# A change to a kernel

A Trainium2 kernel in raw Bass. Each change is traced through the code before it is run; then its result is given, and at the end why.

## The inputs

From the reference program:

~~~python
D_MODEL = 1024
BATCH = 1
SEQ = 512
DEPTH = 1
GRID_W = 64
CTX_LEN = 256
N_FOURIER_GROUPS = 4
FOURIER_GROUP_DIM = 128
FOURIER_WIDTH = N_FOURIER_GROUPS * FOURIER_GROUP_DIM
DN_HEADS = 8
DN_HEAD_DIM = 128
DN_WIDTH = DN_HEADS * DN_HEAD_DIM
DN_CONV = 3
DN_CHUNK = 64
N_DIR = 2
N_BRANCH = 2
D_FF = 2816
FFN_CONV = 3
NORM_EPS = 1e-6
L2_EPS = 1e-6
OFF_F = 0
OFF_Q = OFF_F + FOURIER_WIDTH
OFF_K = OFF_Q + DN_WIDTH
OFF_V = OFF_K + DN_WIDTH
OFF_Z = OFF_V + DN_WIDTH
OFF_B = OFF_Z + DN_WIDTH
OFF_A = OFF_B + N_DIR * DN_HEADS
OFF_G = OFF_A + N_DIR * DN_HEADS
IN_WIDTH = OFF_G + N_BRANCH * D_MODEL
DEPTH_2 = 2
HEAD_DIM = 64
N_HEADS = D_MODEL // HEAD_DIM
INNER = N_HEADS * HEAD_DIM
ROT_DIM = HEAD_DIM // 4
ROPE_THETA = 500000.0
DSWA_GROUPS = ((128, 1), (512, 4), (2048, 16))
N_GROUPS = len(DSWA_GROUPS)
BLOCK = 128
N_MIXERS = 2
EPS = 1e-6
FOX_IN = 4 * INNER + N_HEADS
DSW_IN = 3 * N_GROUPS * INNER + INNER
_drawn_inputs = setup_inputs
def setup_inputs(seed=0):
    out = dict(first_inputs(seed))
    for name, value in second_inputs(seed + 1).items():
        if name != "x":
            out[name + "_2"] = value
    return out
def setup_inputs(seed=0):
    import zlib
    import numpy as np
    out = dict(_drawn_inputs(seed))
    spreads = {}
    factors = {'ctx': 4.86,
     'c_ctx': 8.0,
     'b_ada': 3.541,
     'norm_pre_mix': 6.587,
     'norm_post_mix': 8.0,
     'norm_pre_ffn': 7.285,
     'norm_post_ffn': 8.0,
     'dn_norm': 8.0,
     'norm_g_2': 8.0,
     'fox_q_norm_2': 8.0,
     'fox_k_norm_2': 8.0,
     'dsw_q_norm_2': 8.0,
     'dsw_k_norm_2': 8.0}
    for name, (base, spread) in spreads.items():
        noise = np.random.default_rng([zlib.crc32(name.encode()), seed]).standard_normal(out[name].shape)
        drawn = base * np.exp(spread * noise) if base else spread * noise
        out[name] = __import__('jax').numpy.asarray(drawn.astype(out[name].dtype))
    for name, factor in factors.items():
        out[name] = (out[name] * factor).astype(out[name].dtype)
    return out
~~~

## The kernel

This version passes the check below. Parts that the changes do not touch are left out, as marked.

~~~python
import math
from contextlib import ExitStack, contextmanager
import concourse.bass as bass
import numpy as np
from concourse import mybir
F32 = mybir.dt.float32
F32R = mybir.dt.float32r
I32 = mybir.dt.int32
ALU = mybir.AluOpType
ACT = mybir.ActivationFunctionType
AX = mybir.AxisListType.X
P = 128
SEQ, CTX, DM = 512, 256, 1024
TX, TC, TT = SEQ // P, CTX // P, (SEQ + CTX) // P
KT = DM // P
# ... lines 16 to 20 left out
NA, DA = 16, 64
NG = 3
# ... lines 23 to 31 left out
def constants():
# ... lines 33 to 61 left out
    hs = np.zeros((NA, NA // 2, P))
# ... lines 63 to 70 left out
def build(nc, d, out, dbg=None, upto=99, inject=None):
    es = ExitStack()
    nsem = [0]
    def sem(name):
        return es.enter_context(nc.semaphore(name))
    def sb(stack, name, shape, dt=F32):
        t = stack.enter_context(nc.sbuf_tensor(name, shape, dt))
        place[t.name] = nc.sbuf_base - 4 * int(np.prod(shape[1:]))
        return t
# ... lines 80 to 89 left out
    def rounded(t):
        if t.name not in aliases:
            aliases[t.name] = nc.alloc_sbuf_tensor_at(t.name + "_r", list(t.shape), F32R, offset=place[t.name])
        return aliases[t.name]
    class Link:
        def __init__(self, eng, s, start=0, turn=None, per=0):
            self.eng, self.s, self.n, self.turn, self.per, self.start = eng, s, start, turn, per, start
        def __call__(self, ins):
            ins.then_inc(self.s, 1)
            self.n += 1
            v = self.n if self.turn is None else self.turn * self.per + self.n
            self.eng.wait_ge(self.s, v)
        def end(self):
            assert self.turn is None or self.n - self.start == self.per, (self.n, self.start, self.per)
    class Ring:
        def __init__(self, buf):
            self.bufs, self.bufrs = [buf[:, j] for j in range(2)], [rounded(buf)[:, j] for j in range(2)]
            self.left = False
            self.ready = [sem(f"slab_ready{j}") for j in range(3)]
            self.used = [sem(f"slab_used{j}") for j in range(3)]
# ... lines 110 to 112 left out
        def load(self, sp, slot, src, turn=0):
            o = self.view(slot, src.shape)
            sp.wait_ge(self.used[slot], turn + (self.n[slot] + 1))
# ... lines 116 to 124 left out
        def wait(self, pe, slot, turn=0):
            pe.wait_ge(self.ready[slot], turn * 16 + 16 * (self.n[slot] + 1))
        def passed(self, a, b):
            self.n = [self.n[0] + a, self.n[1] + b]
        def start_split(self, plan, slots, loads0, loads1):
# ... lines 130 to 132 left out
            self.rounded = [sem(f"slab_rounded{j}") for j in range(3)]
            self.split_done = [sem(f"slab_split{j}") for j in range(3)]
        def where(self, q):
            return self.at[self.base + q]
        def uses(self, q):
            j, n = self.where(q)
            return self.used[j], self.n[j] + n + 2
        def load_split(self, sp, q):
            if self.base + q < len(self.plan):
                j, n = self.where(q)
                src = self.plan[self.base + q]
                if self.n[j] + n + 1 > 0:
                    sp.wait_ge(self.used[j], self.n[j] + n + 1)
                dst, half = self.view(j, src.shape), src.shape[1] // 2
                for e in range(2):
                    part = (slice(None), e) if len(src.shape) == 4 else (slice(None), slice(e * half, (e + 1) * half))
                    sp.dma_start(dst[part], src[part]).then_inc(self.ready[j], 16)
# ... lines 150 to 158 left out
        def split(self, dve, q, turn=0, per=0, size=2048, own=None):
# ... lines 160 to 162 left out
            t = turn * (per // 2) if per else 0
            raw, low, hi = self.bufs[j][:, 0:size], self.bufrs[j][:, 0:size], self.bufrs[j][:, 2048:2048 + size]
            dve.wait_ge(self.ready[j], t * 32 + (16 * self.ready0[j] + 32 * (n + 1)))
            nc.vector.tensor_copy(hi, raw).then_inc(self.rounded[j], 1)
            dve.wait_ge(self.rounded[j], t + (n + 1))
            c = own or size
            nc.vector.tensor_tensor(low[:, 0:c], raw[:, 0:c], hi[:, 0:c].bitcast(F32), ALU.subtract).then_inc(self.split_done[j], 1)
        def finish_split(self, dve):
            if self.left:
                self.split(dve, 1)
            self.left = False
        def passed_split(self, n, left=False):
            self.base += n
            self.left = left
        def wait_split(self, pe, q, turn=0, per=0):
            j, n = self.where(q)
            pe.wait_ge(self.split_done[j], (turn * (per // 2) if per else 0) + (n + 1))
    def product3(o, w, a, start, stop):
# ... lines 181 to 187 stand in the diff
            j, _ = ring.where(q + half)
            for m in range(4):
                if half == 0 and before is not None:
                    before(m)
                for k in range(nk // 2):
                    kk = half * (nk // 2) + k
# ... lines 194 to 202 stand in the diff
        return (lambda slab, m, k, kk: [x[:, k, m * P:(m + 1) * P] for x in slab]), (lambda slab, m, k, kk: [x[:, kk, 0:SEQ] for x in act])
    def tm(act, tokens=None):
        tokens = tokens or (lambda x, kk, t: x[:, kk, t * P:(t + 1) * P])
        return (lambda slab, m, k, kk: [tokens(x, kk, m) for x in act]), (lambda slab, m, k, kk: [x[:, k, :] for x in slab])
    with es:
        bank = [es.enter_context(nc.psum_tensor(f"bank{i}", [P, 512], F32)) for i in range(8)]
        sq = sb(es, "squares", [P, 6, P])
        ident, m_le, m_gt, m_ge, m_lt, m_ones = (sq[:, i, :] for i in range(6))
        col = sb(es, "columns", [P, 97])
# ... lines 212 to 215 left out
        gtrow = sb(es, "gate_rows", [P, 2, DM])
        att = sb(es, "attention_masks", [P, 3, P])
        half = sb(es, "minus_half", [P, P])
        small = sb(es, "small_constants", [P, 4, 16])
        xt = sb(es, "x_tm", [P, TX, DM])
        ring = Ring(sb(es, "slab_ring", [P, 2, 4096]))
        s_mm, s_ev, s_st = sem("product_done"), sem("evacuated"), sem("staged")
# ... lines 223 to 225 left out
        def k_halves(w, c, nk=KT):
            w = w.rearrange("(k p) n -> p k n", p=P)
            return [w[:, h * nk // 2:(h + 1) * nk // 2, c:c + 512] for h in range(2)]
        def both(w, c, nk=KT):
            return k_halves(w, c, nk) + k_halves(w, c + 512, nk)
# ... lines 231 to 239 left out
        plan_dsw = both(d["dsw_w_in_2"][0], 3 * NG * DM) + both(d["dsw_w_out_2"][0], 0)
        def split_all(dve, s, hi, x, lo, base=0):
            nc.vector.tensor_copy(hi, x).then_inc(s, 1)
            dve.wait_ge(s, base + 1)
            nc.vector.tensor_tensor(lo, x, hi.bitcast(F32), ALU.subtract).then_inc(s, 1)
# ... lines 245 to 247 left out
        s_ld, s_lc = sem("x_loaded"), sem("ctx_loaded")
# ... lines 249 to 254 left out
        def head_piece(sp, j, h, done):
            src = win[:, :, bass.ds(h * P + PIECE_AT[j], P)]
            sp.dma_start(ring.view(0, [P, 4, KT, P])[:, j], src).then_inc(done, 16)
        def front():
            with ExitStack() as ph:
# ... lines 260 to 268 left out
                s_ra, s_row, s_tr, s_col, s_cs, s_ss, s_rs, s_xn, s_tp, s_rw, s_re, s_rt, s_mod, s_out = map(sem, (
                    "front_rows_a front_rows front_columns_turned front_columns_stored front_c_ready front_sums front_rstd "
                    "front_normed front_turned front_rows_product front_rows_stored front_rows_turned front_mod_chain front_scaled").split())
                s_ev = [sem("front_stored_act"), sem("front_stored_dve")]
                s_w = [sem(f"front_ada_slab{j}") for j in range(4)]
                s_set, s_fold = sem("front_memsets"), sem("front_fold_rows")
# ... lines 275 to 283 left out
                with nc.Block() as block:
                    @block.sync
                    def _(sp):
# ... lines 287 to 293 left out
                        sp.dma_start(xt[:], d["x"][0].rearrange("(t p) n -> p t n", p=P)).then_inc(s_ld, 16)
# ... lines 295 to 298 left out
                        for j in range(2):
                            sp.sem_inc(ring.used[j], 1)
# ... lines 301 to 361 left out
                    def _(pe):
# ... lines 363 to 369 left out
                        def turn(n):
# ... lines 371 to 455 left out
                    def _(pool):
                        pool.wait_ge(s_ss, z["ss"] + nb)
                        nc.gpsimd.tensor_scalar(ss[:, 1, :], ss[:, 0, :], 1.0 / DM, EPS, ALU.mult, ALU.add).then_inc(s_rs, 1)
                        pool.wait_ge(s_rs, z["rs"] + 1)
                        nc.gpsimd.tensor_tensor(ss[:, 2, :], ss[:, 1, :], half[:, 0:nb], ALU.pow).then_inc(s_rs, 1)
# ... lines 461 to 500 left out
        def post_norm(part, ph, name, xin=None, junk=None):
# ... lines 502 to 530 left out
        def first_mixer():
# ... lines 532 to 542 left out
            with ExitStack() as ph:
# ... lines 544 to 557 left out
                D = sb(ph, "decay_units", [P, 12, P])
                DT = sb(ph, "decay_units_t", [P, 8, P])
# ... lines 560 to 567 left out
                S = sb(ph, "state", [P, 2, 2, P])
# ... lines 569 to 610 left out
                WB, AB, CB, HB, XB = (5, 0, 4), (4, 5, 0), (6, 3, 7), (6, 4), (5, 0)
# ... lines 612 to 617 left out
                with nc.Block() as block:
# ... lines 619 to 648 left out
                    def _(pe):
# ... lines 650 to 673 left out
                        def turn(h, more):
# ... lines 675 to 865 left out
                    def _(act):
                        def fill(h, ahead, piece):
                            n = ("q", "ctx", "k", "v").index(piece)
                            ev["projected"].wait(act, h, n + 1, ahead)
                            for j, cols, bk, o in PIECES[piece]:
                                dst = SEQ + 3 if piece == "ctx" else 1
# ... lines 872 to 882 left out
                        def turn(h, more):
# ... lines 884 to 889 left out
                            for n, b in enumerate((5, 6, 4, 0, 5)):
# ... lines 891 to 893 left out
                                dst = D[:, 4 * n:4 * n + 4, :] if n < 3 else DT[:, 4 * n - 12:4 * n - 8, :]
# ... lines 895 to 1032 left out
                    def _(dve):
# ... lines 1034 to 1051 left out
                        def turn(h, more):
# ... lines 1053 to 1112 left out
                            for s, cd in enumerate(STEPS):
# ... lines 1114 to 1130 left out
                                if s >= 2:
# ... lines 1132 to 1135 left out
                                    for dr, c in enumerate(cd):
                                        src = ob[:, dr * P:(dr + 1) * P]
                                        dst = oacc[:, c, :]
# ... lines 1139 to 1204 left out
            with ExitStack() as ph:
# ... lines 1206 to 1213 left out
                hh = sb(ph, "h_high", [P, KT, SEQ])
# ... lines 1215 to 1222 left out
                with nc.Block() as block:
# ... lines 1224 to 1235 left out
                    def _(pe):
# ... lines 1237 to 1255 left out
                        with pe.Fori(0, 2) as i:
                            for n, (src, nk) in enumerate((((hhr, hTr), KT), ((hhr, hTr), KT), ((fTr, for_), 4), ((ohr, oTr), KT))):
                                def before(m):
# ... lines 1259 to 1269 left out
                                slab_products(pe, ring, 2 + 2 * n, bank[4 * (n % 2):4 * (n % 2) + 4], *fm(src), m_pr, i * 16 + (4 * n + 4),
                                              nk=nk, turn=i, per=8, before=before)
# ... lines 1272 to 1295 left out
                    def _(pool):
                        post_pool(pool)
# ... lines 1298 to 1346 left out
                def _(sp):
                    s_inj = sem("inject")
                    sp.wait_ge(s_ld, 16)
                    sp.dma_start(xt[:], d["inject"].rearrange("(t p) n -> p t n", p=P)).then_inc(s_inj, 16)
                    sp.wait_ge(s_inj, 16)
                    plan = (plan_ffn if upto == 6 else []) + (plan_fox if upto in (6, 7) else []) + plan_dsw
                    nf = len(plan_ffn) if upto == 6 else 0
                    ring.start_split(plan, [q % 3 for q in range(nf)] + [q % 2 for q in range(len(plan) - nf)], ring.n[0], ring.n[1])
                    for q in range(2):
                        ring.load_split(sp, q)
                @block.vector
                def _(dve):
                    for q in range(2):
                        ring.split(dve, q)
        def ffn():
            with ExitStack() as fs:
# ... lines 1363 to 1365 left out
                OWN, NS = 1024, FT // 2
# ... lines 1367 to 1377 left out
                with nc.Block() as block:
                    @block.sync
                    def _(sp):
                        for q in range(2, FT + NS):
                            ring.load_split(sp, q)
# ... lines 1383 to 1423 left out
                    def _(pool):
                        def rest(e):
                            j, n = ring.where(e)
                            raw, low, hi = ring.bufs[j][:, OWN:2048], ring.bufrs[j][:, OWN:2048], ring.bufrs[j][:, 2048 + OWN:4096]
# ... lines 1428 to 1469 left out
                    def _(dve):
                        def gate(f):
                            dve.wait_ge(f_s, f + 1)
                            dve.wait_ge(*ring.uses(f))
                            nc.vector.tensor_tensor(gT[:, f, :], gT[:, f, :], bank[4 + f % 4][:], ALU.mult).then_inc(f_g, 1)
# ... lines 1475 to 1498 left out
        def out_project(name, oT_, hi, ahead=True):
# ... lines 1500 to 1502 left out
                def _(sp):
                    for q in range(2, 6 if ahead else 4):
                        ring.load_split(sp, q)
                @block.tensor
                def _(pe):
                    for j in range(2):
                        slab_products(pe, ring, 2 * j, bank[j:8:2], *tm((rounded(hi), rounded(oT_))), o_p, 4 * j + 4)
# ... lines 1510 to 1525 left out
        def fox_heads(slabs, slabsr, load_pair, w_sems, h, gs, oh, gcol, ncT):
            w_ld, w_hi, w_lo = w_sems
            N, NC = KT, TX + 1
            JOBS = ((0, 1), (2,), (3,))
            blocks = [(sum(u + 1 for u in range(us[0])), sum(u + 1 for u in range(us[-1] + 1))) for us in JOBS]
            nunits = [2 * len(us) for us in JOBS]
            before = lambda n, j: 8 * n + sum(nunits[:j])
            crep = gtrow[:].rearrange("p b (a n) -> p b a n", a=2)
            with ExitStack() as ph:
                sem = ph.enter_context(local_sems())
# ... lines 1536 to 1547 left out
                with nc.Block() as block:
                    @block.sync
                    def _(sp):
                        for n in range(2, N):
                            sp.wait_ge(f_p, NC * (n - 1))
                            load_pair(sp, n)
                        sp.wait_ge(f_p, NC * (N - 1))
                        for q in range(2):
                            ring.load_split(sp, q)
# ... lines 1557 to 1657 left out
                    def _(act):
                        def high(n, half):
                            j = 2 * (n % 2) + half
                            act.wait_ge(w_ld[j], 64 * (n // 2 + 1))
                            nc.scalar.copy(slabsr[:, j, 2048:4096], slabs[:, j, 0:2048]).then_inc(w_hi[j], 1)
# ... lines 1663 to 1746 left out
                    def _(pool):
                        for n in range(N):
                            pool.wait_ge(f_sm, n + 1)
                            nc.gpsimd.tensor_tensor(ss[:, 1, :], ss[:, 0, :], small[:, 3, :], ALU.add).then_inc(f_rs, 1)
                            pool.wait_ge(f_rs, 2 * n + 1)
                            nc.gpsimd.tensor_tensor(ss[:, 2, :], ss[:, 1, :], half[:, 0:16], ALU.pow).then_inc(f_rs, 1)
                    @block.vector
                    def _(dve):
                        def low(n, half):
                            j = 2 * (n % 2) + half
                            dve.wait_ge(w_hi[j], n // 2 + 1)
                            nc.vector.tensor_tensor(slabsr[:, j, 0:2048], slabs[:, j, 0:2048], slabsr[:, j, 2048:4096].bitcast(F32),
                                                    ALU.subtract).then_inc(w_lo[j], 1)
# ... lines 1760 to 1782 left out
                        def store_out(n):
# ... lines 1784 to 1789 left out
                            nc.vector.tensor_tensor(rounded(gs)[:, n, :], gs[:, n, :], rounded(oh)[:, n, :].bitcast(F32), ALU.subtract).then_inc(f_sp, 1)
# ... lines 1791 to 1793 left out
                        def norm(n):
                            dve.wait_ge(f_rs, 2 * n + 2)
                            xu = qk[:, n % 2].rearrange("p t (u n) -> p (t u) n", n=DA)
                            nc.vector.tensor_tensor(xu, xu, ss[:, 2, :].unsqueeze(2).broadcast_to([P, 16, DA]), ALU.mult).then_inc(f_n, 1)
# ... lines 1798 to 1822 left out
        def fox():
            fw = d["fox_w_in_2"][0].rearrange("(k p) n -> p k n", p=P)
            with ExitStack() as fs:
                sem = fs.enter_context(local_sems())
                room = sb(fs, "fox_slab_room", [P, 2, 4096])
# ... lines 1828 to 1830 left out
                gs = sb(fs, "fox_gate_fm", [P, KT, SEQ])
# ... lines 1832 to 1834 left out
                hh = sb(fs, "fox_h_high", [P, KT, SEQ])
                gcol = sb(fs, "fox_gains", [P, 2])
                w_qkvg = fw[:, :, 0:4 * DM].rearrange("p k (i n) -> p k i n", i=4)
                w_ld, w_hi, w_lo = ([sem(f"fox_slab_{x}{j}") for j in range(4)] for x in ("loaded", "high", "low"))
                def load_pair(sp, n):
                    for half in range(2):
                        j = 2 * (n % 2) + half
                        dst = slabs[:, j, 0:2048].rearrange("p (k i n) -> p k i n", k=4, i=4)
                        for x in range(4):
                            sp.dma_start(dst[:, :, x], w_qkvg[:, 4 * half:4 * half + 4, x, n * P:(n + 1) * P]).then_inc(w_ld[j], 16)
                with ExitStack() as ph:
# ... lines 1846 to 1848 left out
                    with nc.Block() as block:
                        @block.sync
                        def _(sp):
                            sp.dma_start(wf[:], fw[:, :, 4 * DM:4 * DM + NA]).then_inc(s_hc, 16)
                            sp.dma_start(bf[:], d["fox_b_f_2"].broadcast_to([P, NA])).then_inc(s_hc, 16)
                            for a in range(2):
                                for i, g in enumerate(("fox_q_norm_2", "fox_k_norm_2")):
                                    sp.dma_start(gcol[DA * a:DA * a + DA, i:i + 1], d[g].rearrange("a n -> n a")).then_inc(s_hc, 16)
                            for n in range(2):
                                load_pair(sp, n)
                            sp.wait_ge(s_hc, 16 * 6)
                    o, n = ROWS_A["g2"]
                    norm_stage("fox", [(xt, 0, col[:, o:o + KT], None)], h)
                    g_mm, g_d, g_a, g_s = sem("forget_products"), sem("forget_dve_chain"), sem("forget_act"), sem("fox_h_split")
                    with nc.Block() as block:
                        @block.tensor
                        def _(pe):
                            for b in range(TX):
                                for k in range(KT):
                                    last = nc.tensor.matmul(bank[0][:, NA * b:NA * b + NA], h[:, k, b * P:(b + 1) * P], wf[:, k, :], start=(k == 0), stop=(k == KT - 1))
                            last.then_inc(g_mm, 1)
                            pe.wait_ge(g_d, 10)
                            for b in range(TX):
                                for s in range(b + 1):
                                    last = nc.tensor.matmul(bank[1][0:NA, b * P:(b + 1) * P], t[:, 5, s, :], m_le if s == b else m_ones, start=(s == 0), stop=(s == b))
                            last.then_inc(g_mm, 1)
                        @block.vector
                        def _(dve):
                            link = Link(dve, g_d)
                            dve.wait_ge(g_mm, 1)
                            f = bank[0][:, 0:TX * NA].rearrange("p (b n) -> p b n", n=NA)
                            link(nc.vector.tensor_scalar(gcol[:, 1:2], gcol[:, 1:2], float(DA) ** 0.5, None, ALU.mult))
                            link(nc.vector.tensor_tensor(t[:, 0], f, bf[:].unsqueeze(1).broadcast_to([P, TX, NA]), ALU.add))
# ... lines 1882 to 1886 left out
                            link(nc.vector.tensor_tensor(t[:, 1], t[:, 3], t[:, 1], ALU.subtract))
                            link(nc.vector.tensor_tensor(t[:, 1], t[:, 4], t[:, 1], ALU.add))
                            link(nc.vector.tensor_scalar(t[:, 0], t[:, 0], 0.0, None, ALU.min))
                            link(nc.vector.tensor_tensor(t[:, 5], t[:, 0], t[:, 1], ALU.subtract))
                            split_all(dve, g_s, rounded(hh)[:], h[:], rounded(h)[:])
                        @block.scalar
                        def _(act):
                            act.wait_ge(g_d, 4)
                            nc.scalar.activation(t[:, 3], t[:, 2], ACT.Exp).then_inc(g_a, 1)
                            act.wait_ge(g_a, 1)
                            nc.scalar.activation(t[:, 4], t[:, 3], ACT.Ln, bias=1.0).then_inc(g_a, 1)
                            act.wait_ge(g_mm, 2)
                            nc.scalar.mul(ncT[:], bank[1][0:NA, :], -1.0).then_inc(g_a, 1)
                fox_heads(slabs, slabsr, load_pair, (w_ld, w_hi, w_lo), (rounded(hh), rounded(h)), gs, oh, gcol, ncT)
                out_project("fox", gs, oh, ahead=False)
        if upto != 8:
            fox()
# ... lines 1904 to 1930 stand in the diff
            UNITS = lambda g: BAND if g == 0 else BLOCKS
            JOBS = lambda g: ((0, 1), (2, 3)) if g == 0 else ((0, 1, 2, 3),)
            nj = [len(JOBS(g)) for g, i in PAIRS]
            job0 = [sum(nj[:n]) for n in range(N + 1)]
            before = lambda n, j: 2 * sum(len(js) for js in JOBS(PAIRS[n][0])[:j]) + 8 * n
            first = lambda g, u: sum(x[4] for x in UNITS(g)[:u])
            with ExitStack() as ph:
                sem = ph.enter_context(local_sems())
                qk = sb(ph, "dsw_qk_tm", [P, 2, TX, 256])
                v = sb(ph, "dsw_v_tm", [P, 3, TX, P])
                sqb = gtrow[:, 0].rearrange("p (t n) -> p t n", t=TX)
# ... lines 1942 to 1947 left out
                f_order = [sem("dsw_high_reordered"), sem("dsw_low_reordered")]
# ... lines 1949 to 1955 left out
                f_p, f_raw, f_sq, f_sm, f_rs, f_ch, f_n, f_t, f_st, f_s, f_mx, f_ex, f_pt, f_ps, f_o, f_os = (sem("dsw_" + x) for x in (
                    "chunk_projected chunk_stored squared sums rstd norm_chain normed turned fm_stored scores_ready max_ready probs_ready "
                    "probs_turned probs_stored out_products out_stored").split())
                def tokens(x, k, n, t):
                    return x[:, k + 1 if n < FIRST else k, t * P:(t + 1) * P]
                with nc.Block() as block:
                    @block.sync
                    def _(sp):
                        for n in range(2, N):
                            sp.wait_ge(f_p, 4 * (n - 1))
                            load_pair(sp, n)
                        for q in range(2):
                            sp.wait_ge(f_p, 4 * (N - 1 + ring.where(q)[0]))
                            ring.load_split(sp, q)
                    @block.tensor
                    def _(pe):
# ... lines 1972 to 1986 left out
                        def scores(n, j):
                            g = PAIRS[n][0]
                            pe.wait_ge(f_st, 2 * n + 2)
                            if before(n, j):
                                pe.wait_ge(f_mx, before(n, j))
                            us = JOBS(g)[j]
                            for u in us:
                                q, _b, _c, k0, nk = UNITS(g)[u]
# ... lines 1995 to 2000 left out
                        def turn_probs(n, j):
                            g = PAIRS[n][0]
                            pe.wait_ge(f_ex, before(n, j) + 2 * len(JOBS(g)[j]))
# ... lines 2004 to 2011 left out
                        def outputs(n, j):
# ... lines 2013 to 2016 left out
                            for u in JOBS(g)[j]:
                                q, _b, _c, k0, nk = UNITS(g)[u]
# ... lines 2019 to 2061 left out
                    def _(act):
                        def high(n, half):
                            j = 2 * (n % 2) + half
                            act.wait_ge(w_ld[j], 48 * (n // 2 + 1))
                            nc.scalar.copy(slabsr[:, j, 1536:3072], slabs[:, j, 0:1536]).then_inc(w_hi[j], 1)
# ... lines 2067 to 2080 left out
                        def exps(n, j):
                            g, i = PAIRS[n]
                            m = before(n, j)
                            for u in JOBS(g)[j]:
                                q, _b, _c, k0, nk = UNITS(g)[u]
# ... lines 2086 to 2138 left out
                    def _(pool):
                        for n in range(N):
                            pool.wait_ge(f_sm, n + 1)
                            nc.gpsimd.tensor_tensor(ss[:, 1, :], ss[:, 0, :], small[:, 3, :], ALU.add).then_inc(f_rs, 1)
                            pool.wait_ge(f_rs, 2 * n + 1)
                            nc.gpsimd.tensor_tensor(ss[:, 2, :], ss[:, 1, :], half[:, 0:16], ALU.pow).then_inc(f_rs, 1)
                    @block.vector
                    def _(dve):
                        link = Link(dve, f_ch)
                        def low(n, half):
                            j = 2 * (n % 2) + half
                            dve.wait_ge(w_hi[j], n // 2 + 1)
                            nc.vector.tensor_tensor(slabsr[:, j, 0:1536], slabs[:, j, 0:1536], slabsr[:, j, 1536:3072].bitcast(F32),
                                                    ALU.subtract).then_inc(w_lo[j], 1)
                        def maxima(n, j):
# ... lines 2154 to 2158 left out
                            for u in us:
                                q, _b, _c, k0, nk = UNITS(g)[u]
# ... lines 2161 to 2219 left out
        def dsw():
# ... lines 2221 to 2225 left out
            with ExitStack() as fs:
                sem = fs.enter_context(local_sems())
                room = sb(fs, "dsw_slab_room", [P, 4096])
# ... lines 2229 to 2231 left out
                O = sb(fs, "dsw_out_fm", [P, NG, KT, SEQ])
                h = sb(fs, "dsw_h_fm", [P, KT + 1, SEQ])
                hh = sb(fs, "dsw_h_high", [P, KT + 1, SEQ])
                stats = sb(fs, "dsw_stats", [P, NG, 2, NA, TX])
                gains = sb(fs, "dsw_gains", [P, NG, 2, 2, DA])
                cs = sb(fs, "rope_cos_sin", [P, 2, 2 * TX, 8])
                PAIRS = [(g, i) for g in range(NG) for i in range(KT)]
                w_qkv = d["dsw_w_in_2"][0][:, 0:3 * NG * DM].rearrange("(k p) (i g n) -> p k i g n", p=P, i=3, g=NG)
                w_ld, w_hi, w_lo = ([sem(f"dsw_slab_{x}{j}") for j in range(4)] for x in ("loaded", "high", "low"))
                def load_pair(sp, n):
                    g, i = PAIRS[n]
                    for half in range(2):
                        j = 2 * (n % 2) + half
                        dst = slabs[:, j, 0:1536].rearrange("p (k i n) -> p k i n", k=4, i=3)
                        for x in range(3):
                            sp.dma_start(dst[:, :, x], w_qkv[:, 4 * half:4 * half + 4, x, g, i * P:(i + 1) * P]).then_inc(w_ld[j], 16)
                with ExitStack() as ph:
# ... lines 2249 to 2251 left out
                    r_l, r_d, r_a = sem("rope_loads"), sem("rope_setup_chain"), sem("rope_tables")
                    with nc.Block() as block:
                        @block.sync
                        def _(sp):
# ... lines 2256 to 2259 left out
                            for i, g in enumerate(("dsw_q_norm_2", "dsw_k_norm_2")):
                                for a in range(2):
                                    sp.dma_start(gains[:, :, i, a, :], d[g].broadcast_to([P, NG, DA])).then_inc(r_l, 16)
# ... lines 2263 to 2265 left out
                        def _(dve):
                            link = Link(dve, r_d)
# ... lines 2268 to 2270 left out
                            link(nc.vector.tensor_tensor(t[:, 1], t[:, 0, :, 0:1].broadcast_to([P, 2 * TX, 8]), inv[:].unsqueeze(1).broadcast_to([P, 2 * TX, 8]), ALU.mult))
# ... lines 2272 to 2279 left out
                            link(nc.vector.tensor_scalar(t[:, 4], t[:, 4], TOP, -TOP, ALU.min, ALU.max))
                        @block.scalar
                        def _(act):
                            act.wait_ge(r_d, 13)
                            nc.scalar.activation(cs[:, 0], t[:, 4], ACT.Sin).then_inc(r_a, 1)
                            nc.scalar.activation(cs[:, 1], t[:, 3], ACT.Sin).then_inc(r_a, 1)
                o, n = ROWS_A["g2"]
                norm_stage("dsw", [(xt, 0, col[:, o + KT:o + 2 * KT], None)], h, hi=hh, at=1)
                dsw_heads(slabs, slabsr, load_pair, PAIRS, (w_ld, w_hi, w_lo), (rounded(hh), rounded(h)), O, stats, gains, cs)
# ... lines 2289 to 2382 stand in the diff
        "positions_2", "norm_g_2", "fox_w_in_2", "fox_b_f_2", "fox_q_norm_2", "fox_k_norm_2", "fox_w_out_2",
        "dsw_w_in_2", "dsw_q_norm_2", "dsw_k_norm_2", "dsw_w_out_2"]
def kernel(**inputs):
    import concourse.bacc as bacc
    from concourse.bass_utils import run_bass_kernel_spmd
    nc = bacc.Bacc("TRN2", target_bir_lowering=False, num_devices=1)
    arrays, d = {}, {}
    for name, a in [(n, inputs[n]) for n in _INS] + list(constants().items()):
# ... lines 2391 to 2398 left out
~~~

## The check

Each version is built for the chip and then run in the instruction-level simulator with its race detector on. The run must end, and the outputs must be finite and agree with the reference within bounds. A version can fail by a data race, a semaphore race, a deadlock, NaN or inf, wrong values, a read of memory that it has not written, or a refusal by the build. The simulator fills memory that was never written with NaN and refuses most reads of bytes that still belong to an earlier tile.

## Change 1, to the kernel above

~~~diff
--- before.py
+++ after.py
@@ -181,7 +181,7 @@
         for n, (i, j) in enumerate(((0, 0), (0, 1), (1, 0))):
             last = nc.tensor.matmul(o, w[i], a[j], start=start and n == 0, stop=stop and n == 2)
         return last
-    def slab_products(pe, ring, q, outs, w_of, a_of, done, value, nk=8, turn=0, per=0, before=None):
+    def slab_products(pe, ring, q, outs, w_of, a_of, done, value, nk=8, turn=0, per=0, before=None, after=None):
         for half in range(2):
             ring.wait_split(pe, q + half, turn, per)
             slab = ring.halves(q + half, [P, nk // 2, 512])
@@ -194,9 +194,11 @@
                     last = product3(outs[m][:], w_of(slab, m, k, kk), a_of(slab, m, k, kk), half == 0 and k == 0, half == 1 and k == nk // 2 - 1)
                 if half == 1:
                     last.then_inc(done, 1)
-            if half == 0:
-                last.then_inc(ring.used[j], 1)
-            else:
+                elif m == 3:
+                    last.then_inc(ring.used[j], 1)
+                if after is not None:
+                    after(half, m)
+            if half == 1:
                 pe.wait_ge(done, value)
                 pe.sem_inc(ring.used[j], 1)
     def fm(act):
@@ -1904,27 +1906,6 @@
         if upto == 7:
             dbg("x3", xt[:])
             return
-        def gate_project(name, h, dst):
-            p, s = sem(name + "_gate_products"), sem(name + "_gate_stored")
-            with nc.Block() as block:
-                @block.sync
-                def _(sp):
-                    for q in range(2, 6):
-                        ring.load_split(sp, q)
-                @block.tensor
-                def _(pe):
-                    for j in range(2):
-                        slab_products(pe, ring, 2 * j, bank[4 * j:4 * j + 4], *fm(h), p, 4 * j + 4)
-                @block.vector
-                def _(dve):
-                    for q in range(2, 5):
-                        ring.split(dve, q)
-                @block.scalar
-                def _(act):
-                    for m in range(8):
-                        act.wait_ge(p, m + 1)
-                        nc.scalar.activation(dst[:, m, :].rearrange("p (n s) -> p s n", s=4), bank[m][:].rearrange("p (s n) -> p s n", s=4), ACT.Silu).then_inc(s, 1)
-            ring.passed_split(4, left=True)
         def dsw_heads(slabs, slabsr, load_pair, PAIRS, w_sems, h, O, stats, gains, cs):
             w_ld, w_hi, w_lo = w_sems
             N = len(PAIRS)
@@ -2289,94 +2270,174 @@
                 ph = fs.enter_context(ExitStack())
                 gs = sb(ph, "dsw_gate_fm", [P, KT, SEQ])
                 wrk = sb(ph, "dsw_weighted", [P, 2 * NG, SEQ])
-                gate_project("dsw", (rounded(hh), rounded(h)), gs)
-                with ExitStack() as ph:
-                    lse = sb(ph, "dsw_lse", [P, 2, NG, TX, NA])
-                    lns = sb(ph, "dsw_ln_sums", [P, NG, NA, TX])
-                    lt = gtrow[0:NA].rearrange("p a n -> p (a n)").rearrange("p (g n) -> p g n", g=NG + 1)
-                    rden = sb(ph, "dsw_weight_sum_inverse", [NA, SEQ])[:]
-                    hs = sb(ph, "head_to_rows", [NA, NA // 2, P])
-                    w = wrk[:].rearrange("p (b g) n -> p b g n", b=2)
-                    c_s, c_l, c_a, c_d, c_t, c_e, c_r, c_m, c_o = map(sem, (
-                        "combine_split combine_loads combine_ln combine_dve combine_turned combine_act combine_rep combine_scaled combine_out").split())
-                    with nc.Block() as block:
-                        @block.sync
-                        def _(sp):
-                            sp.dma_start(hs[:], d["k_hs"]).then_inc(c_l, 16)
-                        @block.scalar
-                        def _(act):
-                            nc.scalar.activation(lns[:], stats[:, :, 1], ACT.Ln).then_inc(c_a, 1)
+                lse = sb(ph, "dsw_lse", [P, 2, NG, TX, NA])
+                lns = sb(ph, "dsw_ln_sums", [P, NG, NA, TX])
+                lt = gtrow[0:NA].rearrange("p a n -> p (a n)").rearrange("p (g n) -> p g n", g=NG + 1)
+                rden = sb(ph, "dsw_weight_sum_inverse", [NA, SEQ])[:]
+                hs = sb(ph, "head_to_rows", [NA, NA // 2, P])
+                hsr = rounded(hs)
+                ltr = rounded(room)[0:NA, 0:2 * NG * SEQ].rearrange("p (a g n) -> p a g n", a=2, g=NG)
+                w = wrk[:].rearrange("p (b g) n -> p b g n", b=2)
+                oc, ocl, och = O[:, 0], rounded(O)[:, 0], rounded(O)[:, 1]
+                e_g, e_s, e_hi, e_p, e_a, e_st = map(sem, (
+                    "end_gate_products end_gate_stored end_slab_high end_out_products end_residual_added out_stored").split())
+                c_l, c_h, c_a, c_d, c_t, c_r, c_m, c_o, c_hi, c_lo = map(sem, (
+                    "combine_loads combine_heads_rounded combine_act combine_dve combine_turned combine_rep combine_scaled combine_out "
+                    "combine_high combine_low").split())
+                GB = [[bank[b] for b in (1, 3, 5, 7)], [bank[b] for b in (0, 2, 4, 6)]]
+                TB = [[bank[b] for b in (0, 2, 4)], [bank[b] for b in (6, 0, 2)]]
+                CB = [bank[b] for b in (1, 3, 5)]
+                out_rows = out[0].rearrange("(t p) n -> p t n", p=P)
+                with nc.Block() as block:
+                    @block.sync
+                    def _(sp):
+                        sp.dma_start(hs[:], d["k_hs"]).then_inc(c_l, 16)
+                        for q in range(2, 8):
+                            ring.load_split(sp, q)
+                        for j in range(2):
+                            c = slice(512 * j, 512 * j + 512)
+                            for t in range(TX):
+                                sp.wait_ge(e_a, 4 * j + t + 1)
+                                sp.dma_start(out_rows[:, t, c], xt[:, t, c]).then_inc(e_st, 16)
+                        sp.wait_ge(e_st, 16 * 8)
+                    @block.tensor
+                    def _(pe):
+                        def turn_lse(x):
                             for g in range(NG):
-                                act.wait_ge(c_t, g + 1)
-                                if g == 0:
-                                    nc.scalar.copy(lt[:, g, :], bank[g][0:NA, :]).then_inc(c_a, 1)
-                                else:
-                                    nc.scalar.copy(lt[:, g, :].rearrange("p (n s) -> p s n", s=4), bank[g][0:NA, :].rearrange("p (s n) -> p s n", s=4)).then_inc(c_a, 1)
-                            act.wait_ge(c_d, 7)
-                            nc.scalar.activation(lt[:, 0:NG, :], lt[:, 0:NG, :], ACT.Exp).then_inc(c_a, 1)
-                        @block.tensor
-                        def _(pe):
-                            pe.wait_ge(c_d, 2)
-                            for x in range(2):
-                                for g in range(NG):
-                                    for b in range(TX):
-                                        last = nc.tensor.transpose(bank[NG * x + g][0:NA, b * P:(b + 1) * P], lse[:, x, g, b, :], ident)
-                                    last.then_inc(c_t, 1)
-                            pe.wait_ge(c_l, 16)
-                            pe.wait_ge(c_d, 14)
-                            for m in range(KT):
-                                for g in range(NG):
-                                    if m >= 2:
-                                        pe.wait_ge(c_m, NG * (m - 2) + g + 1)
-                                    nc.tensor.matmul(bank[3 * (m % 2) + g][:], hs[:, m, :], lt[:, g, :], start=True, stop=True).then_inc(c_r, 1)
-                        @block.vector
-                        def _(dve):
-                            link = Link(dve, c_d)
-                            dve.wait_ge(c_a, 1)
-                            link(nc.vector.tensor_tensor(lse[:, 0].rearrange("p g t h -> p g h t"), lns[:], stats[:, :, 0], ALU.subtract))
-                            link(nc.vector.reciprocal(lse[:, 1].rearrange("p g t h -> p g h t"), stats[:, :, 1]))
-                            dve.wait_ge(c_a, 4)
-                            link(nc.vector.tensor_tensor(lt[:, 3, :], lt[:, 0, :], lt[:, 1, :], ALU.max))
-                            link(nc.vector.tensor_tensor(lt[:, 3, :], lt[:, 3, :], lt[:, 2, :], ALU.max))
+                                if x and g:
+                                    pe.wait_ge(c_a, g + 1)
+                                for b in range(TX):
+                                    last = nc.tensor.transpose(TB[x][g][0:NA, b * P:(b + 1) * P], lse[:, x, g, b, :], ident)
+                                last.then_inc(c_t, 1)
+                        def rep_weights(m):
                             for g in range(NG):
-                                link(nc.vector.tensor_tensor(lt[:, g, :], lt[:, g, :], lt[:, 3, :], ALU.subtract))
-                            dve.wait_ge(c_a, 5)
-                            link(nc.vector.tensor_tensor(lt[:, 3, :], lt[:, 0, :], lt[:, 1, :], ALU.add))
-                            link(nc.vector.tensor_tensor(lt[:, 3, :], lt[:, 3, :], lt[:, 2, :], ALU.add))
-                            link(nc.vector.reciprocal(rden, lt[:, 3, :]))
-                            dve.wait_ge(c_t, 2 * NG)
+                                if m:
+                                    pe.wait_ge(c_m, NG * (m - 1) + g + 1)
+                                elif g == 0:
+                                    pe.wait_ge(c_h, 1)
+                                    pe.wait_ge(c_d, 16)
+                                    pe.wait_ge(e_s, 4)
+                                for a in range(2):
+                                    last = nc.tensor.matmul(CB[g][:], hsr[:, m, :], ltr[:, a, g, :], start=(a == 0), stop=(a == 1))
+                                last.then_inc(c_r, 1)
+                        def after_gate(half, m):
+                            if (half, m) == (1, 0):
+                                pe.wait_ge(c_d, 2)
+                                turn_lse(0)
+                            if (half, m) == (1, 2):
+                                turn_lse(1)
+                        def before_gate(m):
+                            if m == 0:
+                                pe.wait_ge(c_d, 13)
+                        def weights_in_gate(half, m):
+                            if (half, m) in ((0, 3), (1, 1), (1, 3)):
+                                rep_weights(((0, 3), (1, 1), (1, 3)).index((half, m)))
+                        def before_out(m):
+                            if m == 0:
+                                pe.wait_ge(e_s, 8)
+                                pe.wait_ge(c_lo, 4)
+                        def weights_in_out(half, m):
+                            if half == 0 and m % 2:
+                                rep_weights(5 + m // 2)
+                            if (half, m) == (0, 3):
+                                rep_weights(7)
+                                pe.wait_ge(c_lo, 8)
+                        slab_products(pe, ring, 0, GB[0], *fm((rounded(hh), rounded(h))), e_g, 4, after=after_gate)
+                        slab_products(pe, ring, 2, GB[1], *fm((rounded(hh), rounded(h))), e_g, 8, before=before_gate, after=weights_in_gate)
+                        for m in (3, 4):
+                            rep_weights(m)
+                        slab_products(pe, ring, 4, GB[1], *tm((och, ocl)), e_p, 4, before=before_out, after=weights_in_out)
+                        slab_products(pe, ring, 6, GB[0], *tm((och, ocl)), e_p, 8, before=lambda m: pe.wait_ge(c_m, NG * KT) if m == 0 else None)
+                    @block.scalar
+                    def _(act):
+                        def gate(m):
+                            act.wait_ge(e_g, m + 1)
+                            nc.scalar.activation(gs[:, m, :].rearrange("p (n s) -> p s n", s=4), GB[m // 4][m % 4][:].rearrange("p (s n) -> p s n", s=4),
+                                                 ACT.Silu).then_inc(e_s, 1)
+                        def high(m):
+                            act.wait_ge(c_o, 3 * m + 3)
+                            nc.scalar.copy(och[:, m, :], oc[:, m, :]).then_inc(c_hi, 1)
+                        nc.scalar.activation(lns[:], stats[:, :, 1], ACT.Ln).then_inc(c_a, 1)
+                        for g in range(NG):
+                            act.wait_ge(c_t, g + 1)
+                            if g == 0:
+                                nc.scalar.copy(lt[:, g, :], TB[0][g][0:NA, :]).then_inc(c_a, 1)
+                            else:
+                                nc.scalar.copy(lt[:, g, :].rearrange("p (n s) -> p s n", s=4), TB[0][g][0:NA, :].rearrange("p (s n) -> p s n", s=4)).then_inc(c_a, 1)
+                        act.wait_ge(c_d, 7)
+                        nc.scalar.activation(lt[:, 0:NG, :], lt[:, 0:NG, :], ACT.Exp).then_inc(c_a, 1)
+                        for m in range(4):
+                            gate(m)
+                        high(0)
+                        for m in range(4, 8):
+                            gate(m)
+                        for m in range(1, KT):
+                            high(m)
+                    @block.vector
+                    def _(dve):
+                        link = Link(dve, c_d)
+                        dve.wait_ge(c_a, 1)
+                        link(nc.vector.tensor_tensor(lse[:, 0].rearrange("p g t h -> p g h t"), lns[:], stats[:, :, 0], ALU.subtract))
+                        link(nc.vector.reciprocal(lse[:, 1].rearrange("p g t h -> p g h t"), stats[:, :, 1]))
+                        dve.wait_ge(c_l, 16)
+                        nc.vector.tensor_copy(hsr[:], hs[:]).then_inc(c_h, 1)
+                        dve.wait_ge(c_a, 4)
+                        link(nc.vector.tensor_tensor(lt[:, 3, :], lt[:, 0, :], lt[:, 1, :], ALU.max))
+                        link(nc.vector.tensor_tensor(lt[:, 3, :], lt[:, 3, :], lt[:, 2, :], ALU.max))
+                        for g in range(NG):
+                            link(nc.vector.tensor_tensor(lt[:, g, :], lt[:, g, :], lt[:, 3, :], ALU.subtract))
+                        ring.split(dve, 2)
+                        dve.wait_ge(c_a, 5)
+                        link(nc.vector.tensor_tensor(lt[:, 3, :], lt[:, 0, :], lt[:, 1, :], ALU.add))
+                        link(nc.vector.tensor_tensor(lt[:, 3, :], lt[:, 3, :], lt[:, 2, :], ALU.add))
+                        link(nc.vector.reciprocal(rden, lt[:, 3, :]))
+                        dve.wait_ge(c_t, 2 * NG)
+                        for g in range(NG):
+                            r, e = TB[1][g][0:NA, :], lt[:, g, :]
+                            if g:
+                                r, e = r.rearrange("p (s n) -> p s n", s=4), e.rearrange("p (n s) -> p s n", s=4)
+                            link(nc.vector.tensor_tensor(e, e, r, ALU.mult))
+                        link(nc.vector.tensor_tensor(lt[:, 0:NG, :], lt[:, 0:NG, :], rden.unsqueeze(1).broadcast_to([NA, NG, SEQ]), ALU.mult))
+                        link(nc.vector.tensor_copy(ltr[:, 0], lt[:, 0:NG, :]))
+                        link(nc.vector.tensor_tensor(ltr[:, 1], lt[:, 0:NG, :], ltr[:, 0].bitcast(F32), ALU.subtract))
+                        ring.split(dve, 3)
+                        def low(m):
+                            dve.wait_ge(c_hi, m + 1)
+                            nc.vector.tensor_tensor(ocl[:, m, :], oc[:, m, :], och[:, m, :].bitcast(F32), ALU.subtract).then_inc(c_lo, 1)
+                        for m in range(KT):
+                            if m >= 2:
+                                dve.wait_ge(c_o, 3 * (m - 1))
+                                low(m - 2)
                             for g in range(NG):
-                                r, e = bank[NG + g][0:NA, :], lt[:, g, :]
-                                if g:
-                                    r, e = r.rearrange("p (s n) -> p s n", s=4), e.rearrange("p (n s) -> p s n", s=4)
-                                link(nc.vector.tensor_tensor(e, e, r, ALU.mult))
-                            link(nc.vector.tensor_tensor(lt[:, 0:NG, :], lt[:, 0:NG, :], rden.unsqueeze(1).broadcast_to([NA, NG, SEQ]), ALU.mult))
-                            for m in range(KT + 2):
-                                if m >= 2:
-                                    dve.wait_ge(c_o, 3 * (m - 1))
-                                    split_all(dve, c_s, rounded(hh)[:, m - 2, :], h[:, m - 2, :], rounded(h)[:, m - 2, :], 2 * (m - 2))
-                                for g in range(NG if m < KT else 0):
-                                    dve.wait_ge(c_r, NG * m + g + 1)
-                                    nc.vector.tensor_tensor(w[:, m % 2, g], O[:, g, m, :], bank[3 * (m % 2) + g][:], ALU.mult).then_inc(c_m, 1)
-                            ring.finish_split(dve)
-                        @block.gpsimd
-                        def _(pool):
-                            for m in range(KT):
-                                pool.wait_ge(c_m, NG * (m + 1))
-                                v = w[:, m % 2]
-                                nc.gpsimd.tensor_tensor(v[:, 0], v[:, 0], v[:, 1], ALU.add).then_inc(c_o, 1)
-                                pool.wait_ge(c_o, 3 * m + 1)
-                                nc.gpsimd.tensor_tensor(v[:, 0], v[:, 0], v[:, 2], ALU.add).then_inc(c_o, 1)
-                                pool.wait_ge(c_o, 3 * m + 2)
-                                nc.gpsimd.tensor_tensor(h[:, m, :], v[:, 0], gs[:, m, :], ALU.mult).then_inc(c_o, 1)
-                out_project("dsw", h, hh)
+                                dve.wait_ge(c_r, NG * m + g + 1)
+                                nc.vector.tensor_tensor(w[:, m % 2, g], O[:, g, m, :], CB[g][:], ALU.mult).then_inc(c_m, 1)
+                            if m == 2:
+                                ring.split(dve, 4)
+                            if m == 6:
+                                ring.split(dve, 5)
+                        for m in range(KT - 2, KT):
+                            low(m)
+                        ring.split(dve, 6)
+                        for j in range(2):
+                            if j == 1:
+                                ring.split(dve, 7)
+                            for t in range(TX):
+                                dve.wait_ge(e_p, 4 * j + t + 1)
+                                c = slice(512 * j, 512 * j + 512)
+                                nc.vector.tensor_tensor(xt[:, t, c], xt[:, t, c], GB[1 - j][t][:], ALU.add).then_inc(e_a, 1)
+                    @block.gpsimd
+                    def _(pool):
+                        for m in range(KT):
+                            pool.wait_ge(c_m, NG * (m + 1))
+                            v = w[:, m % 2]
+                            nc.gpsimd.tensor_tensor(v[:, 0], v[:, 0], v[:, 1], ALU.add).then_inc(c_o, 1)
+                            pool.wait_ge(c_o, 3 * m + 1)
+                            nc.gpsimd.tensor_tensor(v[:, 0], v[:, 0], v[:, 2], ALU.add).then_inc(c_o, 1)
+                            pool.wait_ge(c_o, 3 * m + 2)
+                            if m % 4 == 0:
+                                pool.wait_ge(e_s, m + 4)
+                            nc.gpsimd.tensor_tensor(oc[:, m, :], v[:, 0], gs[:, m, :], ALU.mult).then_inc(c_o, 1)
         dsw()
-        s_out = sem("out_stored")
-        with nc.Block() as block:
-            @block.sync
-            def _(sp):
-                sp.dma_start(out[0].rearrange("(t p) n -> p t n", p=P), xt[:]).then_inc(s_out, 16)
-                sp.wait_ge(s_out, 16)
 _OUTS = [((1, SEQ, DM), "float32")]
 _INS = ["x", "c", "ctx", "c_ctx", "w_ada", "b_ada", "norm_pre_mix", "norm_post_mix", "norm_pre_ffn", "norm_post_ffn",
         "w_in", "conv_qkv", "a_log", "dt_bias", "dn_norm", "w_fourier", "w_dn", "w_out", "w_up", "conv_ffn", "w_down",
~~~

### Trace

1. Hunks in order.
 - `slab_products` gains `after`; the half-0 release of `ring.used[j]` moves into the m loop at `m == 3`.
 - `gate_project` goes, with its loads 2..5, splits 2..4 and `passed_split(4, left=True)`.
 - The combine block, `out_project("dsw", ...)` and the output store become one Block. It uses `GB[0]`=banks 1,3,5,7, `GB[1]`=0,2,4,6, `TB`=(0,2,4) then (6,0,2), and `CB`=1,3,5. Weights are split into `ltr` over `room`; `oc`/`ocl` lie over `O[:,0]`, `och` over `O[:,1]`. There are sixteen semaphores.

2. `slab_products`. For half 0, m=3, `last` is still the last matmul of that half, so the slab is released exactly once, as before. Matmuls complete in program order (the Trainium skill's TensorE page), so that increment covers all four m. The release precedes `after(0, 3)`, so a wait inside the callback cannot hold the next load. Callers without `after` are unchanged.

3. Ring counts. The plan has eight dsw slabs: four for the gate, four for the output. The removed code split 2, 3, 4 and left slab 5 to `finish_split`, so 0 and 1 arrive already split. The new code loads `range(2, 8)` and splits 2,3,4,5,6,7: each once. The missing `passed_split` is harmless, since q 0..7 is counted from one unchanged base and nothing follows.

4. Start of the chain. ACT does Ln (c_a=1); DVE links give c_d 1, 2; PE waits `c_d, 2` after (1,0) and turns into banks 0,2,4 (c_t 1..3). The open groups are in 1,3,5,7, so no `start` clears another's bits. ACT copies give c_a 2,3,4. After (1,2), x=1: g=0 goes to bank 6, unused; g=1 to bank 0 after c_a>=2, which is its copy; g=2 to bank 2 after c_a>=3, its copy. Each reuse is guarded.

5. c_d count: 1-2 lse, 3-4 max, 5-7 subtract, 8-9 add, 10 reciprocal, 11-13 products with `TB[1]`, 14 scale, 15 `ltr` high, 16 `ltr` low. ACT's Exp waits 7. `before_gate` waits 13, so DVE's reads of banks 6,0,2 are over before slab 2 writes; bank 4 was read by the copy that gave c_a=4, which c_d 3 followed. `rep_weights(0)` waits 16. All agree.

6. Does DVE's `ring.split(dve, 2)` before c_a 5 block? Slab 2 loads when slab 0 is released at half 0, m=3 of the first product, which needs nothing from DVE in this block. Split 3 needs slab 1 released after e_g 4; PE's last wait before that is c_a 3. ACT gets there with c_t 2, issued earlier by PE. No cycle.

7. Weights and banks 1,3,5. `rep_weights(0)` waits `e_s, 4`: gates 0..3 have been read. Later m wait `c_m, NG * (m - 1) + g + 1`: for m=1, g=0 this is 1, exactly the product that read `CB[0]`; for m=7, g=2 it is 21, the last product of m=6. The calls are m=0,1,2 inside slab 2, 3 and 4 between, 5 at (0,1), 6 and 7 at (0,3): all eight. The concurrent group is in banks 0,2,4,6.

8. Middle trips for a cycle. ACT runs gates 0..3, `high(0)`, gates 4..7, `high(1..7)`. `high(0)` needs c_o 3, from Pool m=0: c_m 3 and e_s 4, both without later gates. DVE at m=2 waits c_o 3 and c_hi 1, then c_r 7..9 from PE at (1,3). At m=3 `low(1)` waits c_hi 2, after gate 7; gate 7 needs e_g 8, raised by PE before `rep_weights(2)`, so it does not need `low(1)`. Pool m=4 waits e_s 8, the same point.

9. PE into slab 4: split 4 is done after DVE's m=2 products, its load released at slab 2 half 0. `before_out` waits e_s 8 and c_lo 4. `low(3)` runs at the head of DVE m=5, before DVE waits c_r 16, and needs c_o 12, fed by `rep_weights(3)`. So c_lo 4 arrives without `rep_weights(5)`. Split 5 follows m=6, and slab 5 needs only slab 3 released by PE after e_g 8.

10. Last trips. After `rep_weights(7)` PE waits c_lo 8. DVE does m=7 (c_m 24), Pool gives c_o 24, ACT `high(7)`, DVE `low(6)`, `low(7)`: c_lo 8. Split 6 waits for slab 6, whose load waits the slab 4 release at (0,3), placed before that wait. Slab 7 follows e_p 4. DVE adds j=0 on e_p 1..4, then splits 7, which PE's last half needs. SP issues load 7 before e_a waits; no cycle.

11. `O` reuse. Product m reads `O[:, 0..2, m]`, then c_m; Pool writes `oc[:, m]` after c_m 3(m+1); ACT writes `och[:, m]`=`O[:,1,m]` after c_o 3m+3, hence after DVE's read; DVE writes `ocl` over `oc` after c_hi m+1, and PE reads after c_lo. Half 0 of slab 4 uses kk 0..3 (c_lo 4), half 1 kk 4..7 (c_lo 8). `w[:, m % 2]` is rewritten at m=2 only after c_o 3. Do Pool's two adds race between themselves? Waits c_o 3m+1 and 3m+2 separate them.

12. Operands. `ltr` needs 2*3*512=3072 of `room`'s 4096 elements, on 16 partitions; c_d 15 and 16 write both halves under the F32R name before a matmul reads them. `hsr` is written by `tensor_copy(hsr[:], hs[:])` after `c_l, 16`; PE waits `c_h, 1`. It is an exact in-place overlap, element on element, not the partial overlap the VectorE page warns of. Pool touches only SBUF, and each DVE product has at most one PSUM input. `slabs` over `room` is set in lines left out; its uses belong to earlier Blocks.

13. Values. `tm((och, ocl))` gives `product3` high first, as the fox call did. High plus low replaces fp32 weights; `hs` picks heads, and the two matmuls add both parts. Whether its entries are exact in F32R depends on lines left out; its name and role suggest ones. Row order stays with the same `rearrange` pairs for g>0 and the gate.

14. Output. Slab 4 writes `GB[1]` after e_s 8; slab 6 writes `GB[0]` after c_m 24, when `CB` is idle and bank 7 was read by gate 3. `GB[1 - j][t]` matches j=0 and j=1. The eight stores share `e_st`, but the only wait is the full 128, so no partial count is trusted. Each store waits e_a 4j+t+1, its own add. `e_hi` is unused.

15. Space: `gs`, `wrk`, `lse`, `lns`, `rden`, `hs` stood together at the old peak too; `ltr`, `och`, `ocl` are aliases, so no growth.

16. No fault is found. The riskiest new access is the write of `oc`/`och` over `O` while later products read it; it is closed by `pool.wait_ge(c_m, NG * (m + 1))` and `act.wait_ge(c_o, 3 * m + 3)`. The tightest wait is c_lo 4, closed by `low(m - 2)` ahead of the c_r wait. The forecast is a pass; residual doubt lies in the omitted lines.

Verdict before the run: it passes the check (chance of passing: 87 in 100).

### Result

The version passed the check. It also gave the right result on a Trainium2 chip.

## Why change 1 passed

A near version deadlocked:

~~~text
DeadlockException: Deadlock detected!
simulate(): machine quiescent with 49 timeline(s) still parked — deadlock:
  core 0 I-16504: parked on SemWait { wait: SyncWait { sync_type: semaphore, id: 103, ant_name: Some("slab_used0"), wait_mode: sem_ge_imm, wait_value: Some(32), wait_reg: None }, receive_overhead_ns: 0 }
  core 0 I-16795: parked on SemWait { wait: SyncWait { sync_type: semaphore, id: 218, ant_name: Some("combine_low"), wait_mode: sem_ge_imm, wait_value: Some(4), wait_reg: None }, receive_overhead_ns: 29 }
~~~

From that version to this one:

~~~diff
--- before.py
+++ after.py
@@ -2339,12 +2339,12 @@
                         def weights_in_out(half, m):
                             if half == 0 and m % 2:
-                                rep_weights(4 + m // 2)
+                                rep_weights(5 + m // 2)
                             if (half, m) == (0, 3):
-                                rep_weights(6)
                                 rep_weights(7)
                                 pe.wait_ge(c_lo, 8)
                         slab_products(pe, ring, 0, GB[0], *fm((rounded(hh), rounded(h))), e_g, 4, after=after_gate)
                         slab_products(pe, ring, 2, GB[1], *fm((rounded(hh), rounded(h))), e_g, 8, before=before_gate, after=weights_in_gate)
-                        rep_weights(3)
+                        for m in (3, 4):
+                            rep_weights(m)
                         slab_products(pe, ring, 4, GB[1], *tm((och, ocl)), e_p, 4, before=before_out, after=weights_in_out)
                         slab_products(pe, ring, 6, GB[0], *tm((och, ocl)), e_p, 8, before=lambda m: pe.wait_ge(c_m, NG * KT) if m == 0 else None)
~~~

The place most easily broken is the PE wait `pe.wait_ge(c_lo, 4)` in `before_out`. The fourth increment of `c_lo` is `low(3)`, which DVE issues at the head of its trip m=5. DVE reaches that head only after the m=4 products, which wait `c_r` 13 to 15. Those increments come from `rep_weights(4)`.

The line that keeps this right is `for m in (3, 4):` ahead of the slab 4 product: `rep_weights(4)` is queued on PE before the wait. It needs only `c_m` 10 to 12, DVE's m=3 products.

In the near version only `rep_weights(3)` came first; `rep_weights(4)` stood in `weights_in_out` at (0, 1), behind the wait. DVE stopped for `c_r` 13, `low(3)` never ran, and PE parked on `combine_low` with wait_value 4. The other parked entry, `slab_used0` at 32, is likely SP waiting to load slab 6 into the slot that slab 4 had not released.

The later `pe.wait_ge(c_lo, 8)` holds because `rep_weights(7)` precedes it and `low(6)`, `low(7)` follow the DVE loop. The rule comes from the code and the message: a wait in a queue cannot depend on an instruction behind it in that queue.

The trace in hindsight. The forecast was right. Step 9 decided it, and step 16 named `c_lo` 4 as the tightest wait, but both stop short. Step 9 says `low(3)` "needs c_o 12, fed by `rep_weights(3)`"; that is true, yet the head of m=5 also lies behind DVE's m=4 products, which need `c_r` 15 from `rep_weights(4)`. The same wording would have let the near version through. Step 7 had noted m=3 and 4 between the slabs without joining the two.

Steps 3, 12 and 13 rested partly on left-out lines: slabs 0 and 1 already split, `slabs` over `room`, and `hs` exact in F32R. The pass settles these for the outputs checked.

To carry over. When work for one engine is interleaved into another product's callbacks, trace each wait back through every earlier trip of the producing engine's loop, and check that each matmul those trips need is queued ahead of the wait.
